# A change to a kernel

A Trainium2 kernel in Tile for eight cores. Each change is traced through the code before it is run; then its result is given, and at the end why.

## The inputs

From the reference program:

~~~python
D_MODEL = 1024
BATCH = 1
SEQ = 4096
DEPTH = 1
CHUNK = 64
EPS = 1e-6
DN_HEADS = 4
DN_HEAD_DIM = 128
DN_WIDTH = DN_HEADS * DN_HEAD_DIM
CONV_K = 4
SW_HEADS = 8
SW_KV_HEADS = 2
SW_GROUP = SW_HEADS // SW_KV_HEADS
SW_HEAD_DIM = 64
SW_WIDTH = SW_HEADS * SW_HEAD_DIM
SW_KV_WIDTH = SW_KV_HEADS * SW_HEAD_DIM
WINDOW = 128
WINDOW_CHUNKS = WINDOW // CHUNK
ROPE_THETA = 10000.0
D_MIX = DN_WIDTH + SW_WIDTH
IN_SPLITS = (DN_WIDTH, DN_WIDTH, DN_WIDTH, DN_WIDTH, DN_HEADS, DN_HEADS,
             SW_WIDTH, SW_KV_WIDTH, SW_KV_WIDTH, SW_WIDTH)
IN_COLS = int(sum(IN_SPLITS))
IN_OFFSETS = [int(o) for o in np.cumsum(IN_SPLITS)[:-1]]
kernel_name = "hybrid_gated_deltanet_swa_sink_sandwich"
_drawn_inputs = setup_float32
def setup_float32(seed: int = 0) -> dict:
    key = jax.random.key(0)
    ks = jax.random.split(key, 12)
    x = jax.random.normal(ks[0], (BATCH, SEQ, D_MODEL), jnp.float32)
    pre_norm_w = 1.0 + 0.05 * jax.random.normal(ks[1], (DEPTH, D_MODEL), jnp.float32)
    w_in = jax.random.normal(ks[2], (DEPTH, D_MODEL, IN_COLS), jnp.float32) * D_MODEL ** -0.5
    conv_w = jax.random.normal(ks[3], (DEPTH, CONV_K, 3 * DN_WIDTH), jnp.float32) * CONV_K ** -0.5
    a_init = jax.random.uniform(ks[4], (DEPTH, DN_HEADS), jnp.float32, 1.0, 16.0)
    dn_a_log = jnp.log(a_init)
    dt = jnp.exp(jax.random.uniform(ks[5], (DEPTH, DN_HEADS), jnp.float32,
                                    np.log(1e-3), np.log(1e-1)))
    dn_dt_bias = dt + jnp.log(-jnp.expm1(-dt))
    dn_out_norm_w = 1.0 + 0.05 * jax.random.normal(ks[6], (DEPTH, DN_HEAD_DIM), jnp.float32)
    sw_sinks = 0.5 * jax.random.normal(ks[7], (DEPTH, SW_HEADS), jnp.float32)
    w_out = jax.random.normal(ks[8], (DEPTH, D_MIX, D_MODEL), jnp.float32) * D_MIX ** -0.5
    post_norm_w = 1.0 + 0.05 * jax.random.normal(ks[9], (DEPTH, D_MODEL), jnp.float32)
    return {"x": x, "pre_norm_w": pre_norm_w, "w_in": w_in, "conv_w": conv_w,
            "dn_a_log": dn_a_log, "dn_dt_bias": dn_dt_bias, "dn_out_norm_w": dn_out_norm_w,
            "sw_sinks": sw_sinks, "w_out": w_out, "post_norm_w": post_norm_w}
def setup_float32(seed=0):
    import zlib
    import numpy as np
    out = dict(_drawn_inputs(seed))
    spreads = {}
    factors = {'sw_sinks': 64.0}
    for name, (base, spread) in spreads.items():
        noise = np.random.default_rng([zlib.crc32(name.encode()), seed]).standard_normal(out[name].shape)
        drawn = base * np.exp(spread * noise) if base else spread * noise
        out[name] = __import__('jax').numpy.asarray(drawn.astype(out[name].dtype))
    for name, factor in factors.items():
        out[name] = (out[name] * factor).astype(out[name].dtype)
    return out
def setup_inputs():
    return {k: jnp.asarray(v).astype(jnp.bfloat16) for k, v in setup_float32(0).items()}
~~~

## The kernel

This version passes the check below. Parts that the changes do not touch are left out, as marked.

~~~python
from contextlib import ExitStack
import ml_dtypes
import numpy as np
from concourse import bass, mybir
from concourse.replica_groups import get_cc_xor_peer_info
BF = mybir.dt.bfloat16
F32 = mybir.dt.float32
A = mybir.AluOpType
AF = mybir.ActivationFunctionType
AX = mybir.AxisListType
T = 256
NW = 2
HALO = 64
W0 = 3
D = 1024
NEG = -1.0e30
LEVELS = ((1, 2), (2, 8), (8, 32), (32, 128))
C_Q, C_K, C_V, C_ZA, C_BA, C_QB, C_KB, C_VB, C_ZB = 0, 512, 1024, 1536, 2048, 2056, 2568, 2696, 2824
ALL = [list(range(8))]
def input_shard_spec():
    return {}
def _const_f32():
    i = np.arange(128)
    tri = (i[:, None] <= i[None, :]).astype(np.float32)
    return tri
# ... lines 26 to 47 left out
def _const_trig():
    pos = np.arange(-HALO, 4096, dtype=np.float64)
    p = np.arange(128) % 32
    ang = (10000.0 ** (-p * 2.0 / 64.0))[:, None] * pos[None, :]
    return np.stack([np.cos(ang), np.sin(ang)], 1).astype(ml_dtypes.bfloat16)
def kernel(tc, ins, outs):
    nc = tc.nc
    with ExitStack() as es:
        _body(tc, nc, es, ins, outs)
class _Engine:
    def __init__(self, sch, name, eng):
        self._s, self._n, self._e = sch, name, eng
    def __getattr__(self, fn):
        f = getattr(self._e, fn)
        if fn in ("dma_start", "preload_act_table_set"):
            if fn != "dma_start":
                self._s.clk[self._n] += 1283.0
            return f
        def call(*a, **k):
            r = f(*a, **k)
            self._s.note(self._n, fn, a, k)
            return r
        return call
class _Schedule:
    def __init__(self, nc, psum):
        self.clk = {"PE": 0.0, "ACT": 0.0, "DVE": 0.0, "POOL": 0.0}
        self.PE = _Engine(self, "PE", nc.tensor)
        self.ACT = _Engine(self, "ACT", nc.scalar)
        self.DVE = _Engine(self, "DVE", nc.vector)
        self.POOL = _Engine(self, "POOL", nc.gpsimd)
        self.psum, self.ring, self.nps = psum, [None] * 8, 0
        self.wr, self.touch, self.flags, self.fin = {}, {}, {}, 0.0
    def ptile(self, shape, dt=F32, tag=None):
        p = self.psum.tile(shape, dt, name="ps", tag="ps")
        i = self.nps % 8
        self.nps += 1
        if self.ring[i] is not None:
            self.wr[p.tensor.name if hasattr(p, "tensor") else p.name] = [(0, 1 << 30, self.touch.get(self.ring[i], 0.0))]
        self.ring[i] = p.name
        return p
    @staticmethod
    def _span(ap):
        if not isinstance(ap.offset, int):
            return 0, 1 << 30
        ps = max(1, ap.ap[0][0])
        lo = ap.offset % ps if ps > 1 else ap.offset
        return lo, lo + sum(st_ * (n - 1) for st_, n in list(ap.ap)[1:]) + 1
    def put(self, ap, t):
        lo, hi = self._span(ap)
        L = self.wr.setdefault(ap.tensor.name, [])
        L[:] = [e for e in L if not (lo <= e[0] and e[1] <= hi)] + [(lo, hi, t)]
    def note(self, eng, fn, a, k):
        aps = [v for v in list(a) + list(k.values()) if hasattr(v, "tensor") and hasattr(v, "ap")]
        outs_ = [k["out"] if "out" in k else a[0]] + ([k["accum_out"]] if k.get("accum_out") is not None else [])
# ... lines 102 to 131 left out
    def _is_psum(v):
        return v.tensor.name.startswith("ps_") or v.tensor.name == "ps"
    def wait_flag(self, f):
        yield ("flag", f)
    def set_flag(self, f):
        self.flags[f] = max(self.fin, self.clk["PE"])
    def run(self, *gens):
        live = [[self.clk["PE"], g, i] for i, g in enumerate(gens)]
        def when(e):
            r = e[0]
            if callable(r):
                r = r()
                if r is not None:
                    e[0] = r
            return r
        while live:
# ... lines 148 to 155 left out
            if ok:
                e = min(ok, key=lambda q: q[1][2])[1]
            else:
                r, e = min(cand, key=lambda q: (q[0], q[1][2]))
                self.clk["PE"] = max(now, r)
# ... lines 161 to 163 left out
            except StopIteration:
                e[1] = None
                live.remove(e)
                continue
            if y is None:
                e[0] = max(self.fin, self.clk["PE"])
            elif y[0] == "free":
# ... lines 171 to 173 left out
            elif y[0] == "flag":
                e[0] = lambda f=y[1]: self.flags.get(f)
            else:
                kids = [[self.clk["PE"], g, e[2]] for g in y[1]]
                i = live.index(e)
                live[i:i] = kids
                def joined(kids=kids):
                    return self.clk["PE"] if all(q[1] is None for q in kids) else None
                e[0] = joined
FREE = ("free",)
def _body(tc, nc, es, ins, outs):
    cst = es.enter_context(tc.sbuf_pool(name="cst", bufs=1))
    wk = es.enter_context(tc.sbuf_pool(name="wk", bufs=1))
    pools = {n: es.enter_context(tc.psum_pool(name="ps" + n, bufs=b)) for n, b in (("A", 8),)}
    x, w_in = ins["x"], ins["w_in"]
    out = outs[0]
    SP = nc.sync
    sch = _Schedule(nc, pools["A"])
    PE, ACT, DVE, POOL, ptile = sch.PE, sch.ACT, sch.DVE, sch.POOL, sch.ptile
    wait_flag, set_flag, run = sch.wait_flag, sch.set_flag, sch.run
    pid = nc.partition_id()
    NC = T // 64
    groups = {"fn": None, "prev": [], "cur": [], "load": None}
    sets = {False: "natural_log_exp_and_others", True: "silu_and_others"}
    def _after(late, early):
        tc.add_manual_dep(late.ins, early.ins.name, mybir.DependencyInfo(mybir.DependencyClass.NoSync, mybir.DependencyReason.DATA), reason="act table")
    def lx(out_, in_, func, **kw):
        G = groups
        silu = func == AF.Silu
        if silu != G["fn"]:
            G["fn"] = silu
            G["prev"], G["cur"] = G["cur"], []
            G["load"] = ACT.preload_act_table_set(sets[silu])
            for p_ in G["prev"]:
                _after(G["load"], p_)
        r_ = ACT.activation(out_, in_, func, **kw)
        _after(r_, G["load"])
        G["cur"].append(r_)
        return r_
    def load_x(w):
        t0 = w * 8 * T
        h = wk.tile([64, D], BF, name="UK" if w else "UQ")
        m = [wk.tile([128, D], BF, name="yo" if w else "xn", bufs=2) for _ in range(T // 128)]
        for t in range(T // 128):
            SP.dma_start(out=m[t][:], in_=x[0, bass.ds(pid * T + (t0 + t * 128), 128), :])
        if w == 0:
            SP.dma_start(out=h[:], in_=x[0, bass.ds((pid * T + (4096 - HALO)) % 4096, HALO), :])
        else:
            SP.dma_start(out=h[:], in_=x[0, bass.ds(pid * T + (t0 - HALO), HALO), :])
        return h, m
# ... lines 224 to 232 left out
    W = cst.tile([128, 8, 3336], BF, name="W")
    wv = w_in[0].rearrange("(k p) c -> p k c", p=128)
    def load_w(c0, c1):
        SP.dma_start(out=W[:, :, c0:c1], in_=wv[:, :, c0:c1])
    nm = 12
    cm = cst.tile([128, nm, 128], BF, name="cm")
    vec = cst.tile([64, 128], BF, name="vec")
# ... lines 240 to 245 left out
    hm = cst.tile([64, 1], F32, name="hm")
# ... lines 247 to 252 left out
    ab = cst.tile([128, 8], BF, name="ab")
    SP.dma_start(out=ab[:, 0:4], in_=ins["dn_a_log"][0, :].partition_broadcast(128))
    SP.dma_start(out=ab[:, 4:8], in_=ins["dn_dt_bias"][0, :].partition_broadcast(128))
    load_w(C_V, C_ZA)
    load_w(C_BA, C_BA + 8)
    cf = cst.tile([128, 128], F32, name="cf")
# ... lines 259 to 262 left out
    dup = [(cm[:, 6 + 2 * g, :], cm[:, 7 + 2 * g, :]) for g in range(2)]
    rfull = cm[:, 10, :]
    ones_b = cm[:, 11, :]
    pv = ptile([128, 64], BF)
    PE.transpose(pv[:], vec[:], ident[0:64, 0:64])
    vecT = cst.tile([128, 64], F32, name="vecT")
    DVE.tensor_copy(vecT[:], pv[:])
    wpre, cw, wn = vecT[:, 0:8], vecT[:, 8:56], vecT[:, 56:57]
    epc = cst.tile([128, 4], F32, name="epc")
    DVE.memset(epc[:, 0:1], 1e-6)
    DVE.memset(epc[:, 1:2], 1.28e-10)
    DVE.memset(epc[:, 2:3], 1.0)
    eps6, epso, one = epc[:, 0:1], epc[:, 1:2], epc[:, 2:3]
    diag = cst.tile([128, 12, 4, 128], BF, name="diag")
    for ct in (4, 5, 6, 7, 0, 1, 2, 3, 8, 9, 10, 11):
        (DVE if ct in (4, 5) else POOL).tensor_tensor(out=diag[:, ct], in0=ident.unsqueeze(1).to_broadcast([128, 4, 128]),
                           in1=cw.rearrange("p (i c) -> p c i", c=12)[:, ct, :].unsqueeze(2).to_broadcast([128, 4, 128]), op=A.mult)
    def late_consts():
        load_w(C_ZA, C_BA)
        load_w(C_ZB, 3336)
        load_w(C_QB, C_ZB)
        for w in range(NW):
            tb = wk.tile([128, 2, HALO + T], BF, name="trb", bufs=2)
            SP.dma_start(out=tb[:], in_=t_t[:, :, bass.ds(pid * T + w * 8 * T, HALO + T)])
            trig.append(tb)
        fmf = cst.tile([1, 128], F32, name="fmf")
        SP.dma_start(out=fmf[:], in_=t_fm[bass.ds(pid, 1), :, :].rearrange("a p f -> p (a f)"))
        sk = cst.tile([128, 4], BF, name="sk")
# ... lines 291 to 293 left out
        DVE.memset(ev[:, 0, 0:512], 0)
        for t_ in qbd:
            DVE.memset(t_[:], 0)
        DVE.tensor_copy(sink[:], sk[:])
        DVE.tensor_copy(fmb[:], fmf[:])
        DVE.tensor_copy(dtb[:], ab[:, 4:8])
        lx(nea[:], ab[:, 0:4], AF.Exp)
        DVE.tensor_scalar(out=nea[:], in0=nea[:], scalar1=-1.0, scalar2=None, op0=A.mult)
    trig = []
    wpost = cst.tile([128, D], BF, name="wpost")
    ev = cst.tile([128, 9, 1024], BF, name="ev")
    fmb = cst.tile([1, 128], BF, name="fmb")
    sink = cst.tile([128, 4], F32, name="sink")
    dtb = cst.tile([128, 4], F32, name="dtb")
    nea = cst.tile([128, 4], F32, name="nea")
    qbd = [cst.tile([128, NC, 2, 64], BF, name=f"qbd{i}") for i in range(2)]
    def rstd_of(ss, np_, scale):
        l = wk.tile([128, 1], F32, name="rl", bufs=4)
        lx(l[0:np_, :], ss, AF.Ln, scale=scale, bias=eps6[0:np_, :])
        r = wk.tile([128, 1], F32, name="rr", bufs=4)
        lx(r[0:np_, :], l[0:np_, :], AF.Exp, scale=-0.5)
        return r
    st = [dict() for _ in range(NW)]
    def norm_x(w):
        h, m = xt[w]
        S = st[w]
        S["xs"] = tuple((m[t][:], 128, HALO + t * 128) for t in range(T // 128)) + ((h[:], 64, 0),)
        for src, np_, off in S["xs"]:
            junk = wk.tile([128, D], BF, name="snd")
            ss = wk.tile([128, 1], F32, name="ss", bufs=4)
            ACT.activation(junk[0:np_, :], src, AF.Square, accum_out=ss[0:np_, :])
            r = rstd_of(ss[0:np_, :], np_, 1.0 / D)
            if off == 0 and w == 0:
                DVE.tensor_scalar(out=r[0:64, :], in0=r[0:64, :], scalar1=hm[:], scalar2=None, op0=A.mult)
            DVE.tensor_scalar(out=src, in0=src, scalar1=r[0:np_, :], scalar2=None, op0=A.mult)
    def trans_x(w):
        S = st[w]
        hT = wk.tile([128, 8, HALO + T], BF, name="hT", bufs=2)
        S["hT"] = hT
        for src, np_, off in S["xs"]:
            p = ptile([128, 8, 128], BF)
            for k in range(8):
                PE.transpose(p[:, k, 0:np_], src[:, k * 128:(k + 1) * 128], ident[0:np_, 0:np_])
            DVE.tensor_tensor(out=hT[:, :, off:off + np_], in0=p[:, :, 0:np_], in1=wpre.unsqueeze(2).to_broadcast([128, 8, np_]), op=A.mult)
            yield FREE
    def proj(hT, c0, lo, n, tag="B"):
        p = ptile([128, 512], F32, tag)
        for k in range(8):
            PE.matmul(p[:, 0:n], lhsT=W[:, k, c0:c0 + 128], rhs=hT[:, k, lo:lo + n], start=(k == 0), stop=(k == 7))
        return p
    def front_dn(w, raw, hook=None):
        S = st[w]
        hT = S["hT"]
        KQ = wk.tile([128, 4, 2, T], BF, name="KQ", bufs=2)
        VT = wk.tile([128, 4, T], BF, name="VT", bufs=2)
        S["KQ"], S["VT"] = KQ, VT
        def conv(item):
            ct, kind, h, xs = item
            pc = ptile([128, 512], F32, "C")
            for i in range(4):
                PE.matmul(pc[:, 0:T], lhsT=diag[:, ct, i, :], rhs=xs[:, i:i + T], start=(i == 0), stop=(i == 3))
            dst = VT[:, h, :] if kind == 2 else KQ[:, h, kind, :]
            if raw:
                (DVE.tensor_copy if h % 2 else ACT.copy)(dst, pc[:, 0:T])
            else:
                lx(dst, pc[:, 0:T], AF.Silu)
        pend = []
        for c0, kind in ((C_K, 0), (C_Q, 1), (C_V, 2)):
            for h in range(4):
                if hook and (kind, h) == (1, 2):
                    yield from hook()
                p = proj(hT, c0 + h * 128, HALO - 3, T + 3)
                xs = wk.tile([128, T + 4], BF, name="xs", bufs=3)
                (ACT.copy if h % 2 else DVE.tensor_copy)(xs[:, 0:T + 3], p[:, 0:T + 3])
                pend.append(((c0 + h * 128) // 128, kind, h, xs))
                if len(pend) > 1:
                    conv(pend.pop(0))
                yield FREE
        conv(pend.pop(0))
        yield FREE
    def silu_dn(w):
        S = st[w]
        for h in range(4):
            kq = S["KQ"][:, h].rearrange("p a t -> p (a t)")
            lx(kq, kq, AF.Silu)
        for h in range(0, 4, 2):
            vt = S["VT"][:, h:h + 2, :]
            lx(vt, vt, AF.Silu)
        yield FREE
    def front_z(w):
        S = st[w]
        hT = S["hT"]
        za = wk.tile([128, 4, T], BF, name="za", bufs=2)
        zb = wk.tile([128, 4, T], BF, name="zb", bufs=2)
        S["za"], S["zb"] = za, zb
        for c0, z in ((C_ZA, za), (C_ZB, zb)):
            for h in range(4):
                p = proj(hT, c0 + h * 128, HALO, T)
                (DVE.tensor_copy if h % 2 else ACT.copy)(z[:, h, :], p[:, 0:T])
                yield FREE
    def silu_z(w):
        S = st[w]
        for z in (S["za"], S["zb"]):
            lx(z[:], z[:], AF.Silu)
        set_flag(("z", w))
    def front_sw(w, tag):
        S = st[w]
        hT, tb = S["hT"], trig[w]
        n = HALO + T
        p = proj(hT, C_KB, 0, n, tag)
        kc = wk.tile([128, 2, HALO + T], BF, name="qc0")
        for cs in range(2):
            DVE.tensor_tensor(out=kc[:, cs, :], in0=p[:, 0:n], in1=tb[:, cs, :], op=A.mult)
        yield FREE
        vb = wk.tile([128, NC, 128], BF, name="vb", bufs=2)
        S["vb"] = vb
        p = ptile([128, 512], F32, tag)
        for c in range(NC):
            for k in range(8):
                PE.matmul(p[:, c * 128:(c + 1) * 128], lhsT=hT[:, k, c * 64:c * 64 + 128], rhs=W[:, k, C_VB:C_VB + 128], start=(k == 0), stop=(k == 7))
        ACT.copy(vb[:].rearrange("p c d -> p (c d)"), p[:])
        yield FREE
        kr = wk.tile([128, 2, HALO + T], BF, name="kr", bufs=2)
        S["kr"] = kr
        for g in range(2):
            d, r = dup[g]
            p = ptile([128, 512], F32, tag)
            PE.matmul(p[:, 0:n], lhsT=d, rhs=kc[:, 0, :], start=True, stop=False)
            PE.matmul(p[:, 0:n], lhsT=r, rhs=kc[:, 1, :], start=False, stop=True)
            ACT.copy(kr[:, g, :], p[:, 0:n])
            yield FREE
        S["ob"] = wk.tile([128, 4, T], BF, name="ob", bufs=2)
        set_flag(("sw", w))
    def swa_lane(w, lane):
        yield from wait_flag(("sw", w))
        S = st[w]
        hT, tb, kr, vb, ob = S["hT"], trig[w], S["kr"], S["vb"], S["ob"]
        tag = "BC"[lane]
        R = 1800.0
        for p4 in (lane, lane + 2):
            g = p4 // 2
            p = proj(hT, C_QB + p4 * 128, HALO, T, tag)
            qc = wk.tile([128, 2, T], BF, name=f"qc{lane}")
            for cs in range(2):
                DVE.tensor_tensor(out=qc[:, cs, :], in0=p[:, 0:T], in1=tb[:, cs, HALO:HALO + T], op=A.mult)
            yield
            p2 = ptile([128, T], F32, tag)
            PE.matmul(p2[:], lhsT=ident, rhs=qc[:, 0, :], start=True, stop=False)
            PE.matmul(p2[:], lhsT=rfull, rhs=qc[:, 1, :], start=False, stop=True)
            qb_ = qbd[lane]
            for hh in range(2):
                sl = slice(hh * 64, hh * 64 + 64)
                ACT.copy(qb_[sl, :, hh, :], p2[sl].rearrange("p (c t) -> p c t", t=64))
            yield
            ps = ptile([128, NC, 128], F32, tag)
            for c in range(NC):
                firstc = w == 0 and c == 0
                PE.matmul(ps[:, c, :], lhsT=qb_[:, c].rearrange("p h t -> p (h t)"), rhs=kr[:, g, c * 64:c * 64 + 128], start=True, stop=not firstc)
                if firstc:
                    PE.matmul(ps[:, c, :], lhsT=ones_b[0:1, :], rhs=fmb[:], start=False, stop=True)
            mx = wk.tile([128, NC], F32, name=f"mx{lane}")
            DVE.tensor_reduce(out=mx[:], in_=ps[:], op=A.max, axis=AX.X)
            skc = sink[:, p4:p4 + 1].to_broadcast([128, NC])
            nmx = wk.tile([128, NC], F32, name=f"nmx{lane}")
            DVE.scalar_tensor_tensor(out=nmx[:], in0=mx[:], scalar=0.125, in1=skc, op0=A.mult, op1=A.max)
            DVE.tensor_scalar(out=nmx[:], in0=nmx[:], scalar1=-1.0, scalar2=None, op0=A.mult)
            pe = wk.tile([128, NC, 128], BF, name=f"pe{lane}")
            sm = wk.tile([128, NC], F32, name=f"sm{lane}")
            for c in range(NC):
                lx(pe[:, c, :], ps[:, c, :], AF.Exp, scale=0.125, bias=nmx[:, c:c + 1], accum_out=sm[:, c:c + 1])
            es_ = wk.tile([128, NC], F32, name=f"es_{lane}")
            lx(es_[:], nmx[:], AF.Exp, bias=sink[:, p4:p4 + 1])
            yield
            DVE.tensor_tensor(out=es_[:], in0=es_[:], in1=sm[:], op=A.add)
            ri = wk.tile([128, NC], F32, name=f"ri{lane}")
            DVE.reciprocal(ri[:], es_[:])
            for c in range(NC):
                DVE.tensor_scalar(out=pe[:, c, :], in0=pe[:, c, :], scalar1=ri[:, c:c + 1], scalar2=None, op0=A.mult)
            yield
            pt = ptile([128, NC, 2, 64], BF, tag)
            for c in range(NC):
                PE.transpose(pt[:, c].rearrange("p h t -> p (h t)"), pe[:, c, :], ident)
            pT = wk.tile([128, NC, 2, 64], BF, name=f"pT{lane}")
            ACT.copy(pT[:].rearrange("p a h t -> p (a h t)"), pt[:].rearrange("p a h t -> p (a h t)"))
            yield
            for hh in range(2):
                po = ptile([128, NC, 64], F32, tag)
                sl = slice(hh * 64, hh * 64 + 64)
                for c in range(NC):
                    PE.matmul(po[sl, c, :], lhsT=vb[:, c, g * 64:(g + 1) * 64], rhs=pT[:, c, hh, :], start=True, stop=True)
                ACT.copy(ob[sl, p4, :], po[sl].rearrange("p c t -> p (c t)"))
            yield FREE
        set_flag(("lane", w, lane))
    NU = T // 128
    NT = 4 * NU
    def dn_gates(w):
        S = st[w]
        hT, KQ = S["hT"], S["KQ"]
        ksq = wk.tile([128, 4, T], BF, name="snd")
        qsq = wk.tile([128, 4, T], BF, name="qsq", bufs=2)
        S["qsq"] = qsq
        DVE.tensor_tensor(out=ksq[:], in0=KQ[:, :, 0], in1=KQ[:, :, 0], op=A.mult)
        pm = ptile([128, 64])
        for u in range(NU):
            for k in range(8):
                PE.matmul(pm[:, u * 8:u * 8 + 8], lhsT=hT[:, k, HALO + u * 128:HALO + (u + 1) * 128], rhs=W[:, k, C_BA:C_BA + 8], start=(k == 0), stop=(k == 7))
        ps = ptile([128, 64])
        for h in range(4):
            for u in range(NU):
                PE.matmul(ps[:, h * NU + u:h * NU + u + 1], lhsT=ksq[:, h, u * 128:(u + 1) * 128], rhs=ones_b[:, 0:1], start=True, stop=True)
        z = wk.tile([128, 2, 4, NU], F32, name=f"z_{w}")
        pmv = pm[:, 0:8 * NU].rearrange("p (u a h) -> p a h u", u=NU, a=2)
        DVE.tensor_tensor(out=z[:, 0], in0=pmv[:, 1], in1=dtb[:].unsqueeze(2).to_broadcast([128, 4, NU]), op=A.add)
        DVE.tensor_scalar(out=z[:, 1], in0=pmv[:, 0], scalar1=-1.0, scalar2=None, op0=A.mult)
        e = wk.tile([128, 2, 4, NU], F32, name=f"e_{w}")
        DVE.scalar_tensor_tensor(out=e[:], in0=z[:], scalar=-1.0, in1=z[:], op0=A.mult, op1=A.max)
        lx(e[:], e[:], AF.Exp, scale=-1.0)
        lx(e[:], e[:], AF.Ln, bias=one)
        sp = wk.tile([128, 2, 4, NU], F32, name=f"sp_{w}")
        DVE.scalar_tensor_tensor(out=sp[:], in0=z[:], scalar=0.0, in1=e[:], op0=A.max, op1=A.add)
        g = wk.tile([128, 4, NU], F32, name=f"g_{w}")
        DVE.tensor_tensor(out=g[:], in0=sp[:, 0], in1=nea[:].unsqueeze(2).to_broadcast([128, 4, NU]), op=A.mult)
        ls = wk.tile([128, NT], F32, name=f"ls_{w}")
        lx(ls[:], ps[:, 0:NT], AF.Ln, bias=eps6)
        lc = wk.tile([128, NT], F32, name=f"lc_{w}")
        DVE.tensor_tensor(out=lc[:], in0=sp[:, 1].rearrange("p h u -> p (h u)"), in1=ls[:], op=A.add)
        vs = wk.tile([128, NT], F32, name=f"vs_{w}")
        lx(vs[:], ls[:], AF.Exp, scale=0.5)
        yield
        pg = ptile([128, 64])
        gf = g[:].rearrange("p h u -> p (h u)")
        PE.matmul(pg[:, 0:NT], lhsT=tri, rhs=gf, start=True, stop=True)
        PE.matmul(pg[:, 32:32 + NT], lhsT=ones_f, rhs=gf, start=True, stop=True)
        eG = wk.tile([128, NT], F32, name=f"eG_{w}")
        lx(eG[:], pg[:, 0:NT], AF.Exp)
        gl = wk.tile([128, NT], F32, name=f"gl_{w}")
        lx(gl[:], pg[:, 32:32 + NT], AF.Exp)
        bj = wk.tile([128, NT], F32, name=f"bj_{w}")
        DVE.tensor_tensor(out=bj[:], in0=pg[:, 0:NT], in1=lc[:], op=A.add)
        DVE.tensor_scalar(out=bj[:], in0=bj[:], scalar1=-1.0, scalar2=None, op0=A.mult)
        ct = wk.tile([128, NT], F32, name=f"ct_{w}")
        DVE.tensor_tensor(out=ct[:], in0=pg[:, 32:32 + NT], in1=bj[:], op=A.add)
        lx(ct[:], ct[:], AF.Exp)
        for h in range(4):
            POOL.tensor_tensor(out=qsq[:, h], in0=KQ[:, h, 1], in1=KQ[:, h, 1], op=A.mult)
        yield FREE
        set_flag(("gates", w))
        S.update(g=g, vs=vs, eG=eG, gl=gl, bj=bj, ct=ct)
    def dn_tok(w):
        S = st[w]
        KQ, VT = S["KQ"], S["VT"]
        pk = ptile([128, NT, 128], BF)
        pv_ = ptile([128, NT, 128], BF)
        for h in range(4):
            for u in range(NU):
                PE.transpose(pk[:, h * NU + u, :], KQ[:, h, 0, u * 128:(u + 1) * 128], ident)
        for h in range(4):
            for u in range(NU):
                PE.transpose(pv_[:, h * NU + u, :], VT[:, h, u * 128:(u + 1) * 128], ident)
        ke = wk.tile([128, NT, 128], BF, name="ke", bufs=1)
        kt = wk.tile([128, NT, 128], BF, name="kt")
        vp = wk.tile([128, NT, 128], BF, name="vp")
        def bc(t):
            return t[:].unsqueeze(2).to_broadcast([128, NT, 128])
        DVE.tensor_tensor(out=ke[:], in0=pk[:], in1=bc(S["eG"]), op=A.mult)
        DVE.tensor_tensor(out=kt[:], in0=pk[:], in1=bc(S["ct"]), op=A.mult)
        DVE.tensor_tensor(out=vp[:], in0=pv_[:], in1=bc(S["vs"]), op=A.mult)
        S.update(ke=ke, kt=kt, vp=vp)
        yield FREE
    def dn_intra(w):
        S = st[w]
        KQ, g, bj = S["KQ"], S["g"], S["bj"]
        EG = wk.tile([128, NT, 128], BF, name="EG")
        DC = wk.tile([128, NT, 128], BF, name="DC", bufs=1)
        UK = wk.tile([128, NT, 128], BF, name="UK")
        UQ = wk.tile([128, NT, 128], BF, name="UQ")
        qe = EG
        S.update(UK=UK, UQ=UQ, qe=qe)
        gf = g[:].rearrange("p h u -> p (h u)")
        for q in range(NT // 4):
            pg = ptile([128, 4, 128])
            for j in range(4):
                n = q * 4 + j
                PE.matmul(pg[:, j, :], lhsT=gf[:, n:n + 1].to_broadcast([128, 128]), rhs=tri, start=(j == 0), stop=True, skip_group_check=True)
            lx(EG[:, q * 4:q * 4 + 4, :], pg[:], AF.Exp)
            PE.matmul(pg[:], lhsT=ident, rhs=negm.unsqueeze(1).to_broadcast([128, 4, 128]), start=False, stop=True, skip_group_check=True)
            for j in range(4):
                n = q * 4 + j
                lx(DC[:, n, :], pg[:, j, :], AF.Exp, bias=bj[:, n:n + 1])
            yield FREE
        set_flag(("intra", w))
        for n2 in range(NT // 2):
            pk = ptile([128, 2, 2, 128])
            for j in range(2):
                h, u = divmod(n2 * 2 + j, NU)
                us = slice(u * 128, (u + 1) * 128)
                PE.matmul(pk[:, j], lhsT=KQ[:, h, 0, us], rhs=KQ[:, h, :, us], start=True, stop=True)
            for a, ua in enumerate((UK, UQ)):
                DVE.tensor_tensor(out=ua[:, n2 * 2:n2 * 2 + 2, :], in0=pk[:, :, a], in1=DC[:, n2 * 2:n2 * 2 + 2, :], op=A.mult)
            yield FREE
        for h in range(4):
            DVE.tensor_tensor(out=qe[:, h * NU:(h + 1) * NU, :], in0=KQ[:, h, 1, :].rearrange("p (u t) -> p u t", t=128), in1=EG[:, h * NU:(h + 1) * NU, :], op=A.mult)
    def dn_inv(w):
        S = st[w]
        UK = S["UK"]
        V = [None] * (NT // 4)
        ib = ident.unsqueeze(1).to_broadcast([128, 4, 128])
        def mm4(lhs, rhs):
            p = ptile([128, 4, 128])
            for j in range(4):
                PE.matmul(p[:, j, :], lhsT=lhs(j), rhs=rhs(j), start=True, stop=True)
            return p
        kcn = [None] * (NT // 4)
        def inv_part(q, w=w):
            s = slice(q * 4, q * 4 + 4)
            def newt():
                return wk.tile([128, 4, 128], BF, name=f"vv{q}", bufs=4)
            def mkum(l):
                um = wk.tile([128, 4, 128], BF, name=f"um{q}", bufs=2)
                DVE.tensor_tensor(out=um[:], in0=UK[:, s, :], in1=lvm[l].unsqueeze(1).to_broadcast([128, 4, 128]), op=A.mult)
                return um
            u0, un = mkum(0), mkum(1)
            v = newt()
            DVE.tensor_tensor(out=v[:], in0=ib, in1=u0[:], op=A.subtract)
            p = mm4(lambda j: u0[:, j, :], lambda j: ident)
            vt = newt()
            DVE.tensor_tensor(out=vt[:], in0=ib, in1=p[:], op=A.subtract)
            yield
# ... lines 622 to 646 left out
            kcn[q] = wk.tile([128, 4, 128], BF, name=f"kcn{q}")
# ... lines 648 to 651 left out
    def dn_scan(w):
        S = st[w]
        V, kcn, vp, kt, UQ, qe, gl = (S[k] for k in ("V", "kcn", "vp", "kt", "UQ", "qe", "gl"))
        ol = wk.tile([128, 4, T], BF, name="ol", bufs=2)
        qf = wk.tile([128, 4, T], BF, name="qf", bufs=2)
        S.update(ol=ol, qf=qf)
        SP_ = [None] * 4
        def scan_head(h, w=w):
            sp = None
            for u in range(NU):
                n = h * NU + u
                q, j = divmod(n, 4)
                us = slice(u * 128, (u + 1) * 128)
                pw = ptile([128, 2, 128])
                if u == 0:
                    PE.matmul(pw[:, 0, :], lhsT=V[q][:, j, :], rhs=vp[:, n, :], start=True, stop=True)
                    PE.matmul(pw[:, 1, :], lhsT=kcn[q][:, j, :], rhs=ident, start=True, stop=True)
                else:
                    PE.matmul(pw[:, 0, :], lhsT=V[q][:, j, :], rhs=vp[:, n, :], start=True, stop=False)
                    PE.matmul(pw[:, 0, :], lhsT=kcn[q][:, j, :], rhs=sp[:, 0, :], start=False, stop=True)
                    PE.matmul(pw[:, 1, :], lhsT=kcn[q][:, j, :], rhs=sp[:, 1, :], start=True, stop=True)
                wt = wk.tile([128, 2, 128], BF, name=f"wt{h}")
                ACT.copy(wt[:], pw[:])
                yield
                pn = ptile([128, 2, 128])
                PE.matmul(pn[:], lhsT=kt[:, n, :], rhs=wt[:], start=True, stop=True)
                sn = wk.tile([128, 2, 128], BF, name=f"sn{h}", bufs=2)
                if u == 0:
                    DVE.tensor_copy(sn[:, 0, :], pn[:, 0, :])
                    DVE.scalar_tensor_tensor(out=sn[:, 1, :], in0=ident, scalar=gl[:, n:n + 1], in1=pn[:, 1, :], op0=A.mult, op1=A.add)
                else:
                    DVE.scalar_tensor_tensor(out=sn[:], in0=sp[:], scalar=gl[:, n:n + 1], in1=pn[:], op0=A.mult, op1=A.add)
                pq = ptile([128, 2, 128])
                for a in range(2):
                    lhs = None if (u == 0 and a == 0) else (ident if u == 0 else sp[:, a, :])
                    if lhs is not None:
                        PE.matmul(pq[:, a, :], lhsT=lhs, rhs=qe[:, n, :], start=True, stop=False)
                    PE.matmul(pq[:, a, :], lhsT=wt[:, a, :], rhs=UQ[:, n, :], start=lhs is None, stop=True)
                ACT.copy(ol[:, h, us], pq[:, 0, :])
                ACT.copy(qf[:, h, us], pq[:, 1, :])
                sp = SP_[h] = sn
                yield
        yield ("fork", [scan_head(h) for h in range(4)])
        snd = S["snd"] = wk.tile([128, 2, 4, 128], BF, name="snd")
        pt = ptile([128, 4, 128], BF)
        for h in range(4):
            PE.transpose(pt[:, h, :], SP_[h][:, 1, :], ident)
            DVE.tensor_copy(snd[:, 0, h, :], SP_[h][:, 0, :])
        ACT.copy(snd[:, 1], pt[:])
        set_flag(("scan", w))
        yield FREE
    def exchange(w):
        S = st[w]
        with tc.collective(replica_groups=ALL, shared_outs=[ev[:, 1:9, :]], sems=1) as cc:
            (recv,) = cc.sems
            inc = cc.remote_dma_broadcast_einops(ev[:, 1:9, :], S["snd"][:].rearrange("p a h e -> p (a h e)"), remote_sem=recv, repeat="R p f -> S p R f")
            cc.wait_inc(recv, inc, acquire=[ev[:, 1:9, :]])
        t = sch.flags[("scan", w)] + 11000.0
        sch.put(ev[:, 1:9, :], t)
        yield ("at", t)
    def chain(w, tag="B"):
        S = st[w]
        def chain_half(hf, w=w):
            fs = slice(hf * 256, hf * 256 + 256)
            for r in range(8):
                p = ptile([128, 256])
                PE.matmul(p[:], lhsT=ident, rhs=ev[:, r + 1, fs], start=True, stop=True, skip_group_check=True)
                for h in range(hf * 2, hf * 2 + 2):
                    hs = slice(h * 128, (h + 1) * 128)
                    PE.matmul(p[:, h * 128 - hf * 256:h * 128 - hf * 256 + 128], lhsT=ev[:, r + 1, 512 + h * 128:512 + (h + 1) * 128], rhs=ev[:, r, hs], start=False, stop=True, skip_group_check=True)
                (DVE.tensor_copy if hf else ACT.copy)(ev[:, r + 1, fs], p[:])
                yield
        yield ("fork", [chain_half(0), chain_half(1)])
        si = wk.tile([128, 4, 128], BF, name="si", bufs=2)
        DVE.tensor_copy(si[:].rearrange("p h e -> p (h e)"), ev[:, bass.ds(pid, 1), 0:512].rearrange("p a f -> p (a f)"))
        if w + 1 < NW:
            DVE.tensor_copy(ev[:, 0, 0:512], ev[:, 8, 0:512])
        S["si"] = si
        set_flag(f"chain{w}")
    def dn_out(w, tag="B"):
        S = st[w]
        ol, qf, si, za, qsq = (S[k] for k in ("ol", "qf", "si", "za", "qsq"))
        oa = wk.tile([128, 4, T], BF, name="oa", bufs=2)
        S["oa"] = oa
        def out_part(hp, w=w):
            hs = slice(hp * 2, hp * 2 + 2)
            p = ptile([128, 2, T])
            for j in range(2):
                PE.matmul(p[:, j, :], lhsT=si[:, hp * 2 + j, :], rhs=qf[:, hp * 2 + j, :], start=True, stop=True)
            o = wk.tile([128, 2, T], BF, name=f"o{hp}")
            DVE.tensor_tensor(out=o[:], in0=p[:], in1=ol[:, hs, :], op=A.add)
            o2 = wk.tile([128, 2, T], BF, name=f"o2{hp}")
            ACT.activation(o2[:], o[:], AF.Square, scale=float(128.0 ** -0.5))
            DVE.scalar_tensor_tensor(out=o2[:], in0=qsq[:, hs, :], scalar=1.28e-4, in1=o2[:], op0=A.mult, op1=A.add)
            yield
            pr = ptile([128, 2, T])
            PE.matmul(pr[:], lhsT=ones_b, rhs=o2[:], start=True, stop=True)
            lx(pr[:], pr[:], AF.Ln, bias=epso)
            lx(o2[:], pr[:], AF.Exp, scale=-0.5)
            DVE.scalar_tensor_tensor(out=o[:], in0=o[:], scalar=wn, in1=o2[:], op0=A.mult, op1=A.mult)
            DVE.tensor_tensor(out=oa[:, hs, :], in0=o[:], in1=za[:, hs, :], op=A.mult)
            yield
        yield ("fork", [out_part(0), out_part(1)])
    def load_res(w):
        if w == 0:
            r = [wk.tile([128, D], BF, name="xn", bufs=2)[:] for _ in range(NU)]
        else:
            kq = wk.tile([128, 4, 2, T], BF, name="KQ", bufs=2)[:].rearrange("p h a t -> p (h a t)")
            r = [kq[:, t * D:(t + 1) * D] for t in range(NU)]
        for t in range(NU):
            SP.dma_start(out=r[t], in_=x[0, bass.ds(pid * T + (w * 8 * T + t * 128), 128), :])
        st[w]["xr"] = r
    def outproj(w, tag="B"):
        yield from wait_flag(("lane", w, 0))
        yield from wait_flag(("lane", w, 1))
        S = st[w]
        oa, ob = S["oa"], S["ob"]
        DVE.tensor_tensor(out=ob[:], in0=ob[:], in1=S["zb"][:], op=A.mult)
        for t in range(NU):
            ts_ = slice(t * 128, (t + 1) * 128)
            xr = S["xr"][t]
            yo = wk.tile([128, D], BF, name="yo", bufs=2)
            ps = []
            ss = wk.tile([128, 2], F32, name="ss2", bufs=4)
            for c in range(2):
                p = ptile([128, 512], F32, tag)
                for k in range(8):
                    src = ob if k >= 4 else oa
                    PE.matmul(p[:], lhsT=src[:, k % 4, ts_], rhs=W[:, k, c * 512:(c + 1) * 512], start=(k == 0), stop=(k == 7))
                ACT.activation(yo[:, c * 512:(c + 1) * 512], p[:], AF.Square, accum_out=ss[:, c:c + 1])
                ps.append(p)
            s1 = wk.tile([128, 1], F32, name="s1", bufs=4)
            DVE.tensor_tensor(out=s1[:], in0=ss[:, 0:1], in1=ss[:, 1:2], op=A.add)
            r = rstd_of(s1[:], 128, 1.0 / D)
            for c in range(2):
                cs = slice(c * 512, (c + 1) * 512)
                DVE.scalar_tensor_tensor(out=yo[:, cs], in0=ps[c][:], scalar=r[:], in1=wpost[:, cs], op0=A.mult, op1=A.mult)
                DVE.tensor_tensor(out=yo[:, cs], in0=yo[:, cs], in1=xr[:, cs], op=A.add)
            emit_out(w, t, yo)
            yield FREE
    eo = nc.dram_tensor("eo_land", [NW * NU, 8, 128, D], BF)
    def emit_out(w, t, yo):
        land = eo[w * NU + t]
        with tc.collective(replica_groups=ALL, shared_outs=[land], sems=1, stream="out", alternate_barrier_sems=True) as cc:
            (recv,) = cc.sems
            for arm in tc.SwitchCoreId([mybir.EngineType.Pool, mybir.EngineType.SP], n=512):
                r = arm.logical % 8
                if r:
                    pi = get_cc_xor_peer_info(arm.logical, r, node_id_4=arm.node_id_4)
                    cc.remote_dma(land[r], yo[:], remote_sem=recv, pid=pi.peer_pid, routing_id=pi.peer_routing_id, dma_engine_mask=pi.peer_dma_mask)
                else:
                    cc.wait_entry_barrier(synchronizes=[])
                    tot = sum(get_cc_xor_peer_info(arm.logical + q, q, node_id_4=arm.node_id_4).peer_dma_mask.bit_count() for q in range(1, 8))
                    cc.wait_inc(recv, tot, acquire=[land])
                    for q in range(8):
                        t0 = w * 8 * T + q * T + t * 128
                        SP.dma_start(out=out[0, t0:t0 + 128, :], in_=yo[:] if q == 0 else land[q])
    def flow0():
        yield from trans_x(0)
        yield from front_dn(0, False, lambda: trans_x(1))
        load_res(0)
        set_flag("dn0")
        yield from dn_gates(0)
        yield from dn_tok(0)
        yield from dn_intra(0)
        yield from dn_inv(0)
        yield from dn_scan(0)
        yield from exchange(0)
        yield from chain(0)
        yield from wait_flag(("z", 0))
        yield from dn_out(0)
        set_flag("dn_out0")
        yield from outproj(0)
    def flow1():
        yield from wait_flag("dn0")
        yield from front_dn(1, True)
        SP.dma_start(out=W[:, :, 0:D], in_=ins["w_out"][0].rearrange("(k p) c -> p k c", p=128))
        set_flag("dn1")
        yield from wait_flag(("intra", 0))
        yield from silu_dn(1)
        yield from dn_gates(1)
        yield from wait_flag(("scan", 0))
        load_res(1)
        yield from dn_tok(1)
        yield from dn_intra(1)
        yield from dn_inv(1)
# ... lines 838 to 841 left out
        yield from wait_flag("dn_out0")
        yield from dn_out(1)
        yield from outproj(1)
    def flow2():
        yield from wait_flag("dn1")
        yield from front_z(0)
        silu_z(0)
        yield from front_z(1)
        silu_z(1)
        yield FREE
    def lane(i):
        yield from wait_flag("dn1")
        for w in range(NW):
            if i == 0:
                yield from front_sw(w, "A")
            yield from swa_lane(w, i)
# ... lines 858 to 862 left out
~~~

## The check

Each version is built for the chip and then run in the instruction-level simulator with its race detector on. The run must end, and the outputs must be finite and agree with the reference within bounds. A version can fail by a data race, a semaphore race, a deadlock, NaN or inf, wrong values, a read of memory that it has not written, or a refusal by the build. The simulator fills memory that was never written with NaN and refuses most reads of bytes that still belong to an earlier tile. Tile gives a tile its slot at its first write; tiles of one tag take their slots in the order in which the code first writes them, while other ready work may be reordered; a deadlock over slots is found when the kernel is built.

## Change 1, to the kernel above

~~~diff
--- before.py
+++ after.py
@@ -193,17 +193,16 @@
     wait_flag, set_flag, run = sch.wait_flag, sch.set_flag, sch.run
     pid = nc.partition_id()
     NC = T // 64
-    groups = {"fn": None, "prev": [], "cur": [], "load": None}
-    sets = {False: "natural_log_exp_and_others", True: "silu_and_others"}
+    groups = {"id": None, "prev": [], "cur": [], "load": None}
+    sets = {AF.Tanh: "exp_and_others", AF.Ln: "natural_log_exp_and_others"}
     def _after(late, early):
         tc.add_manual_dep(late.ins, early.ins.name, mybir.DependencyInfo(mybir.DependencyClass.NoSync, mybir.DependencyReason.DATA), reason="act table")
     def lx(out_, in_, func, **kw):
         G = groups
-        silu = func == AF.Silu
-        if silu != G["fn"]:
-            G["fn"] = silu
+        if func != G["id"]:
+            G["id"] = func
             G["prev"], G["cur"] = G["cur"], []
-            G["load"] = ACT.preload_act_table_set(sets[silu])
+            G["load"] = ACT.preload_act_table_set(sets[func])
             for p_ in G["prev"]:
                 _after(G["load"], p_)
         r_ = ACT.activation(out_, in_, func, **kw)
@@ -266,7 +265,8 @@
     pv = ptile([128, 64], BF)
     PE.transpose(pv[:], vec[:], ident[0:64, 0:64])
     vecT = cst.tile([128, 64], F32, name="vecT")
-    DVE.tensor_copy(vecT[:], pv[:])
+    DVE.tensor_copy(vecT[:, 0:8], pv[:, 0:8])
+    DVE.tensor_scalar(out=vecT[:, 8:57], in0=pv[:, 8:57], scalar1=0.5, scalar2=None, op0=A.mult)
     wpre, cw, wn = vecT[:, 0:8], vecT[:, 8:56], vecT[:, 56:57]
     epc = cst.tile([128, 4], F32, name="epc")
     DVE.memset(epc[:, 0:1], 1e-6)
@@ -297,7 +297,7 @@
         DVE.tensor_copy(sink[:], sk[:])
         DVE.tensor_copy(fmb[:], fmf[:])
         DVE.tensor_copy(dtb[:], ab[:, 4:8])
-        lx(nea[:], ab[:, 0:4], AF.Exp)
+        ACT.activation(nea[:], ab[:, 0:4], AF.Exp)
         DVE.tensor_scalar(out=nea[:], in0=nea[:], scalar1=-1.0, scalar2=None, op0=A.mult)
     trig = []
     wpost = cst.tile([128, D], BF, name="wpost")
@@ -311,7 +311,7 @@
         l = wk.tile([128, 1], F32, name="rl", bufs=4)
         lx(l[0:np_, :], ss, AF.Ln, scale=scale, bias=eps6[0:np_, :])
         r = wk.tile([128, 1], F32, name="rr", bufs=4)
-        lx(r[0:np_, :], l[0:np_, :], AF.Exp, scale=-0.5)
+        ACT.activation(r[0:np_, :], l[0:np_, :], AF.Exp, scale=-0.5)
         return r
     st = [dict() for _ in range(NW)]
     def norm_x(w):
@@ -353,10 +353,9 @@
             for i in range(4):
                 PE.matmul(pc[:, 0:T], lhsT=diag[:, ct, i, :], rhs=xs[:, i:i + T], start=(i == 0), stop=(i == 3))
             dst = VT[:, h, :] if kind == 2 else KQ[:, h, kind, :]
-            if raw:
-                (DVE.tensor_copy if h % 2 else ACT.copy)(dst, pc[:, 0:T])
-            else:
-                lx(dst, pc[:, 0:T], AF.Silu)
+            th = wk.tile([128, T], F32, name=f"o2{h % 2}")
+            lx(th[:], pc[:, 0:T], AF.Tanh)
+            DVE.scalar_tensor_tensor(out=dst, in0=th[:], scalar=1.0, in1=pc[:, 0:T], op0=A.add, op1=A.mult)
         pend = []
         for c0, kind in ((C_K, 0), (C_Q, 1), (C_V, 2)):
             for h in range(4):
@@ -371,30 +370,19 @@
                 yield FREE
         conv(pend.pop(0))
         yield FREE
-    def silu_dn(w):
-        S = st[w]
-        for h in range(4):
-            kq = S["KQ"][:, h].rearrange("p a t -> p (a t)")
-            lx(kq, kq, AF.Silu)
-        for h in range(0, 4, 2):
-            vt = S["VT"][:, h:h + 2, :]
-            lx(vt, vt, AF.Silu)
-        yield FREE
     def front_z(w):
         S = st[w]
         hT = S["hT"]
         za = wk.tile([128, 4, T], BF, name="za", bufs=2)
         zb = wk.tile([128, 4, T], BF, name="zb", bufs=2)
         S["za"], S["zb"] = za, zb
-        for c0, z in ((C_ZA, za), (C_ZB, zb)):
+        for c0, z in ((C_ZB, zb), (C_ZA, za)):
             for h in range(4):
                 p = proj(hT, c0 + h * 128, HALO, T)
-                (DVE.tensor_copy if h % 2 else ACT.copy)(z[:, h, :], p[:, 0:T])
+                th = wk.tile([128, T], F32, name=f"o{h % 2}")
+                lx(th[:], p[:, 0:T], AF.Tanh, scale=0.5)
+                DVE.scalar_tensor_tensor(out=z[:, h, :], in0=th[:], scalar=1.0, in1=p[:, 0:T], op0=A.add, op1=A.mult)
                 yield FREE
-    def silu_z(w):
-        S = st[w]
-        for z in (S["za"], S["zb"]):
-            lx(z[:], z[:], AF.Silu)
         set_flag(("z", w))
     def front_sw(w, tag):
         S = st[w]
@@ -460,15 +448,15 @@
             pe = wk.tile([128, NC, 128], BF, name=f"pe{lane}")
             sm = wk.tile([128, NC], F32, name=f"sm{lane}")
             for c in range(NC):
-                lx(pe[:, c, :], ps[:, c, :], AF.Exp, scale=0.125, bias=nmx[:, c:c + 1], accum_out=sm[:, c:c + 1])
+                ACT.activation(pe[:, c, :], ps[:, c, :], AF.Exp, scale=0.125, bias=nmx[:, c:c + 1], accum_out=sm[:, c:c + 1])
             es_ = wk.tile([128, NC], F32, name=f"es_{lane}")
-            lx(es_[:], nmx[:], AF.Exp, bias=sink[:, p4:p4 + 1])
+            ACT.activation(es_[:], nmx[:], AF.Exp, bias=sink[:, p4:p4 + 1])
             yield
             DVE.tensor_tensor(out=es_[:], in0=es_[:], in1=sm[:], op=A.add)
             ri = wk.tile([128, NC], F32, name=f"ri{lane}")
             DVE.reciprocal(ri[:], es_[:])
             for c in range(NC):
-                DVE.tensor_scalar(out=pe[:, c, :], in0=pe[:, c, :], scalar1=ri[:, c:c + 1], scalar2=None, op0=A.mult)
+                DVE.tensor_scalar(out=pe[:, c, :], in0=pe[:, c, :], scalar1=ri[:, c:c + 1], scalar2=0.5, op0=A.mult, op1=A.mult)
             yield
             pt = ptile([128, NC, 2, 64], BF, tag)
             for c in range(NC):
@@ -507,7 +495,7 @@
         DVE.tensor_scalar(out=z[:, 1], in0=pmv[:, 0], scalar1=-1.0, scalar2=None, op0=A.mult)
         e = wk.tile([128, 2, 4, NU], F32, name=f"e_{w}")
         DVE.scalar_tensor_tensor(out=e[:], in0=z[:], scalar=-1.0, in1=z[:], op0=A.mult, op1=A.max)
-        lx(e[:], e[:], AF.Exp, scale=-1.0)
+        ACT.activation(e[:], e[:], AF.Exp, scale=-1.0)
         lx(e[:], e[:], AF.Ln, bias=one)
         sp = wk.tile([128, 2, 4, NU], F32, name=f"sp_{w}")
         DVE.scalar_tensor_tensor(out=sp[:], in0=z[:], scalar=0.0, in1=e[:], op0=A.max, op1=A.add)
@@ -518,22 +506,22 @@
         lc = wk.tile([128, NT], F32, name=f"lc_{w}")
         DVE.tensor_tensor(out=lc[:], in0=sp[:, 1].rearrange("p h u -> p (h u)"), in1=ls[:], op=A.add)
         vs = wk.tile([128, NT], F32, name=f"vs_{w}")
-        lx(vs[:], ls[:], AF.Exp, scale=0.5)
+        ACT.activation(vs[:], ls[:], AF.Exp, scale=0.5)
         yield
         pg = ptile([128, 64])
         gf = g[:].rearrange("p h u -> p (h u)")
         PE.matmul(pg[:, 0:NT], lhsT=tri, rhs=gf, start=True, stop=True)
         PE.matmul(pg[:, 32:32 + NT], lhsT=ones_f, rhs=gf, start=True, stop=True)
         eG = wk.tile([128, NT], F32, name=f"eG_{w}")
-        lx(eG[:], pg[:, 0:NT], AF.Exp)
+        ACT.activation(eG[:], pg[:, 0:NT], AF.Exp)
         gl = wk.tile([128, NT], F32, name=f"gl_{w}")
-        lx(gl[:], pg[:, 32:32 + NT], AF.Exp)
+        ACT.activation(gl[:], pg[:, 32:32 + NT], AF.Exp)
         bj = wk.tile([128, NT], F32, name=f"bj_{w}")
         DVE.tensor_tensor(out=bj[:], in0=pg[:, 0:NT], in1=lc[:], op=A.add)
         DVE.tensor_scalar(out=bj[:], in0=bj[:], scalar1=-1.0, scalar2=None, op0=A.mult)
         ct = wk.tile([128, NT], F32, name=f"ct_{w}")
         DVE.tensor_tensor(out=ct[:], in0=pg[:, 32:32 + NT], in1=bj[:], op=A.add)
-        lx(ct[:], ct[:], AF.Exp)
+        ACT.activation(ct[:], ct[:], AF.Exp)
         for h in range(4):
             POOL.tensor_tensor(out=qsq[:, h], in0=KQ[:, h, 1], in1=KQ[:, h, 1], op=A.mult)
         yield FREE
@@ -575,11 +563,11 @@
             for j in range(4):
                 n = q * 4 + j
                 PE.matmul(pg[:, j, :], lhsT=gf[:, n:n + 1].to_broadcast([128, 128]), rhs=tri, start=(j == 0), stop=True, skip_group_check=True)
-            lx(EG[:, q * 4:q * 4 + 4, :], pg[:], AF.Exp)
+            ACT.activation(EG[:, q * 4:q * 4 + 4, :], pg[:], AF.Exp)
             PE.matmul(pg[:], lhsT=ident, rhs=negm.unsqueeze(1).to_broadcast([128, 4, 128]), start=False, stop=True, skip_group_check=True)
             for j in range(4):
                 n = q * 4 + j
-                lx(DC[:, n, :], pg[:, j, :], AF.Exp, bias=bj[:, n:n + 1])
+                ACT.activation(DC[:, n, :], pg[:, j, :], AF.Exp, bias=bj[:, n:n + 1])
             yield FREE
         set_flag(("intra", w))
         for n2 in range(NT // 2):
@@ -747,7 +735,7 @@
             pr = ptile([128, 2, T])
             PE.matmul(pr[:], lhsT=ones_b, rhs=o2[:], start=True, stop=True)
             lx(pr[:], pr[:], AF.Ln, bias=epso)
-            lx(o2[:], pr[:], AF.Exp, scale=-0.5)
+            ACT.activation(o2[:], pr[:], AF.Exp, scale=-0.5)
             DVE.scalar_tensor_tensor(out=o[:], in0=o[:], scalar=wn, in1=o2[:], op0=A.mult, op1=A.mult)
             DVE.tensor_tensor(out=oa[:, hs, :], in0=o[:], in1=za[:, hs, :], op=A.mult)
             yield
@@ -828,7 +816,6 @@
         SP.dma_start(out=W[:, :, 0:D], in_=ins["w_out"][0].rearrange("(k p) c -> p k c", p=128))
         set_flag("dn1")
         yield from wait_flag(("intra", 0))
-        yield from silu_dn(1)
         yield from dn_gates(1)
         yield from wait_flag(("scan", 0))
         load_res(1)
@@ -845,9 +832,7 @@
     def flow2():
         yield from wait_flag("dn1")
         yield from front_z(0)
-        silu_z(0)
         yield from front_z(1)
-        silu_z(1)
         yield FREE
     def lane(i):
         yield from wait_flag("dn1")
~~~

### Trace

1. Hunks in diff order.
 - `groups`/`sets`/`lx`: the group key becomes the function itself. Only `AF.Tanh` and `AF.Ln` have sets, and the load waits for the previous group.
 - `vecT`: columns 0:8 are copied and 8:57 are scaled by 0.5; 57:64 are no longer written.
 - `late_consts`, `rstd_of`: Exp moves to plain `ACT.activation`.
 - `conv`: a new `th` tile [128, T] F32 under names `o20`/`o21`, a Tanh from PSUM, then a `scalar_tensor_tensor` into KQ/VT. `raw` goes unused.
 - `silu_dn` and `silu_z` are removed. `front_z` takes a `th` under `o0`/`o1`, computes zb before za, and sets `("z", w)` itself.
 - `swa_lane`: Exp is plain, and `pe` is scaled by `ri` and 0.5.
 - `dn_gates`, `dn_intra`, `out_part`: Exp is plain, Ln stays in `lx`.
 - `flow1`, `flow2`: the calls to the removed helpers go.

2. Table sets. Can `lx` be called with a key missing from `sets`? The printed `lx` calls left are Ln in `rstd_of`, two Ln in `dn_gates`, Ln in `out_part`, and Tanh in `conv` and `front_z`. Both keys exist. Parts of `late_consts` and `dn_inv` are marked as left out; no further call is shown. Is Exp valid at any point between loads? The Trainium skill's ScalarE page lists tanh in `exp_and_others` along with exp, and both exp and ln in `natural_log_exp_and_others`. Exp may therefore float freely between the two kinds of group. For an Exp ahead of the first preload, the same page says that the compiler back end puts a load before each activation that needs one. Square, used without `lx` as before, is not grouped at all.

3. Halved weights. Let c be the true convolution. `cw = vecT[:, 8:56]` is halved and `diag` is built from it in BF, an exact power-of-two scaling. So pc = c/2, th = tanh(c/2), and dst = (th + 1)·c/2 = c·sigmoid(c) = silu(c). For c = 2: pc = 1, th = 0.7616, dst = 1.7616, and silu(2) = 1.7616. Both windows use the same `diag`, and flow1 no longer calls `silu_dn(1)`, so no second Silu is applied.

4. Halving 8:57 also covers column 56, which is `wn`. Is the output norm then off by two? In `front_z`, p is unscaled, th = tanh(p/2), and z = (th + 1)·p = 2·silu(p). `out_part` computes `o*wn*o2`, then times `za`: (wn/2)·(2·silu) restores the product. The RMS is taken from `o` before `wn`, so it is untouched. zb is doubled too. `outproj` multiplies `ob` by `zb`, and `ob` comes from `pe` after `scalar2=0.5`, so the factors cancel. The row sum `sm` is accumulated by Exp before the 0.5, so `ri` stays correct. The large sinks go through `nmx` = -max(0.125·mx, sink), so Exp arguments stay at or below zero.

5. Unwritten bytes. Does anything read `vecT[:, 57:64]`, now without a writer? `wpre` is 0:8, `cw` is 8:56 and `wn` is 56:57, which end at 57. `pv` is still read from the bank after the transpose; 0:8 and 8:57 are written before `diag` uses them. No printed reader goes beyond 57.

6. Operand legality. `scalar_tensor_tensor` in `conv` has in0 = `th` in SBUF F32 and in1 = PSUM `pc`: one PSUM tensor input, which the VectorE rule permits. Its output is BF in SBUF. In `front_z` the same form reads `p`. The `tensor_scalar` on `pv` reads bf16 from PSUM, which is a read and is allowed at any dtype. In the lane, scalar1 is a [128, 1] F32 pointer and scalar2 an immediate; the two-pointer dtype rule is not involved.

7. Sizes. `th` is 256·4 = 1024 bytes per partition. `o`/`o2` in `out_part` are 2·256·2 = 1024 bytes. The tags share slots of equal size, so SBUF does not grow.

8. Slot order on `o20`/`o21` (bufs 1). front_dn(0), first trip: th for h = 0 takes `o20`, is written by Tanh and read by the next DVE instruction. h = 1 takes `o21`; h = 2 takes `o20` again after that read. The last trips, kind 2 with h = 2 and 3, repeat this. front_dn(1) starts after flag `dn0`. `out_part(0)` for window 0 follows `wait_flag(("z", 0))`, and flow2 sets that only after `dn1`, which follows front_dn(1). So every `th` here is read before the first `o2` is requested. That tag has a clean sequence.

9. Slot order on `o0`/`o1`. Here front_z(1) is not ordered against dn_out(0) by a flag, since dn_out(0) waits only for `("z", 0)`. `out_part` holds `o` across its `yield`. Could front_z(1) emit a Tanh into `o0` in that gap? Then the Tanh would wait for `o` to be released. The later Ln in `out_part` would open a new group, whose load follows that Tanh, and `o` is released only after an operation that needs this Ln. That would be a cycle, found at the build. So the question is emission order.

10. The order comes from `run`, whose printed rule takes the lowest index among ready generators; parts of `run` and the final `run` call are left out. After `dn1`, flow2 has 16 projections, each 8 matmuls of 256 columns: about 8·109 ns = 0.9 us, some 14 us in all, each trip yielding FREE. Before dn_out(0), flow0 must pass gates, tok, intra, the multi-level inverse and two scan chunks of two dependent stages. It then waits in `exchange` until `flags[("scan", 0)] + 11000`, followed by eight serial `chain` links. Those dependent stages leave PE gaps, and flow2 has no latency of its own to wait for. front_dn(1), 12 trips of about 1.3 us, is also filler during gates to inverse. So front_z(1) most likely ends well before dn_out(0) begins; no printed line enforces it.

11. dn_out(1) against front_z(1): lines 838 to 841 of flow1 are left out. front_z(1) precedes `("z", 1)`, and dn_out(1) also waits for `dn_out0`, later still by step 10.

12. Other cycles from the new alternation of Ln and Tanh. A load waits for earlier-emitted activations only. A cycle needs an earlier Tanh or Ln that waits for a later release. `pc`, `p` and `pr` in PSUM are consumed before the next yield; `th` also. The `rl` tiles are read by the next Exp. Only the case in step 9 has that shape.

13. Removed waits. `silu_dn` held one FREE yield and no flag; `dn_gates(1)` still follows `("intra", 0)`. KQ, VT, za and zb are now written by DVE before their readers, and Tile's tracking covers Tanh and DVE both reading one PSUM bank. `("z", w)` is set at the end of `front_z`, after both loops, hence after both z tiles are emitted.

14. Weighing. The algebra closes in every branch, the operands are legal, and no new read lacks a writer. The riskiest new access is `th` under `o0`/`o1` in front_z(1) beside dn_out(0); `t = sch.flags[("scan", w)] + 11000.0` and the chain behind it make the overlap unlikely. The forecast is a pass, with a slot deadlock at the build as the remaining danger.

Verdict before the run: it passes the check (chance of passing: 79 in 100).

### Result

The version deadlocked.

~~~text
concourse.bass_interp.DeadlockException: Deadlock detected!
Tile o1_2102 (needed by I-2103, InstActivation from kernel.py::67) is waiting for a slot of tag 'o1' (without tag= or offset=, a tile's tag is its name) of pool 'wk' (bufs=1); all of that tag's slots are held by o1_2055.
Tile o0_2121 (needed by I-2122, InstActivation from kernel.py::67) is waiting for a slot of tag 'o0' (without tag= or offset=, a tile's tag is its name) of pool 'wk' (bufs=1); all of that tag's slots are held by o0_2047.
If the tiles on a line above must be live at the same time, raise bufs= for their tag or give some of them another tag.
Core 0, ins I-2104, InstTensorScalarPtr from kernel.py::67 deadlocked waiting for instruction I-2103, InstActivation from kernel.py::67 to complete in instruction I-2104
Core 0, ins I-2123, InstTensorScalarPtr from kernel.py::67 deadlocked waiting for instruction I-2122, InstActivation from kernel.py::67 to complete in instruction I-2123
Core 0, ins I-2126, InstLoadActFuncSet from kernel.py::205 deadlocked waiting for instruction I-2103, InstActivation from kernel.py::67 to start in instruction I-2126
Core 0, ins I-2126, InstLoadActFuncSet from kernel.py::205 deadlocked waiting for instruction I-2122, InstActivation from kernel.py::67 to start in instruction I-2126
Core 0, ins I-2127, InstActivation from kernel.py::67 deadlocked waiting for instruction I-2126, InstLoadActFuncSet from kernel.py::205 to start in instruction I-2127
Core 0, ins I-2142, InstActivation from kernels/tile_own_4
~~~

## Trying a fix

Step 9 found it: th tiles o1_2102 and o0_2121 want slots held by out_part's o1_2055 and o0_2047; load I-2126 must follow Tanh I-2103 and I-2122, and Ln I-2127 follows the load. The repair keeps front_z's Tanh off these slots, using its own PSUM tile instead.

~~~diff
--- before.py
+++ after.py
@@ -380,7 +380,7 @@
             for h in range(4):
                 p = proj(hT, c0 + h * 128, HALO, T)
-                th = wk.tile([128, T], F32, name=f"o{h % 2}")
-                lx(th[:], p[:, 0:T], AF.Tanh, scale=0.5)
-                DVE.scalar_tensor_tensor(out=z[:, h, :], in0=th[:], scalar=1.0, in1=p[:, 0:T], op0=A.add, op1=A.mult)
+                DVE.tensor_copy(z[:, h, :], p[:, 0:T])
+                lx(p[:, 0:T], p[:, 0:T], AF.Tanh, scale=0.5)
+                DVE.scalar_tensor_tensor(out=z[:, h, :], in0=p[:, 0:T], scalar=1.0, in1=z[:, h, :], op0=A.add, op1=A.mult)
                 yield FREE
         set_flag(("z", w))
~~~

The Tanh of front_z now needs only p, whose uses all precede the yield, so it cannot wait for out_part. No SBUF is added, and the last operation has one PSUM input. conv may keep o20 and o21, since flag dn1 puts both front_dn calls before dn_out(0). The projection is rounded to BF before the product, as in the original kernel, while Tanh stays F32. The remaining risk is a second slot cycle from the changed emission order, which weighs little. Chance of passing: 86 in 100.

The patched version passed the check.

The run confirms that the build and the simulated run end, with outputs within bounds; it was not run on a chip, and it does not test `conv`'s slots apart. The patch cures the fault for the check. "So it cannot wait for out_part" is too wide: `p` can wait in the PSUM ring for an `out_part` tile, whose uses are emitted earlier. It gives up the F32 projection in the product. Separate tags for `th`, one for each value of `h % 2`, would also separate the slots, but their 2048 bytes per partition would have to be freed from other tiles first, since the pools already take nearly all of the about 208 KiB.

## Why change 1 failed

A tag's tiles take its slots in the order of their first writes, so when all slots of the tag are held (here `bufs=1`), a tile whose last read is not yet emitted blocks a later tile of that tag. The message shows the held slots, and the printed `_after(G["load"], p_)` supplies the rest: a load waits for every activation that `lx` put in the previous group. The Ln of `out_part` waits for its load, and the last reads of `o` need that Ln's result, which closes the cycle. The message does not name the windows; that front_z(1) met dn_out(0) is inferred from the wait for `("z", 0)`. The earlier kernel had no `th` in `front_z`; its ungrouped copies wrote `z` straight from `p`, so it had no such pair.

On a chip. The build stops while the instructions are being ordered, so no program exists and nothing reaches a chip.

The trace in hindsight. Step 9 built the exact cycle; step 10 then dismissed it with "So front_z(1) most likely ends well before dn_out(0) begins". That rested on a time estimate, although the same step admits "no printed line enforces it". It took flow2 for free filler, but `ok` is chosen by lowest index in the printed line `min(ok, key=lambda q: q[1][2])`, and flow2 competes with flow1 and both lanes after `dn1`. Its projections need not be done when the chain ends.

Step 11's claim that `("z", 1)` guards dn_out(1) rests on no printed line, and its "later still by step 10" leans on the same estimate. Step 12's "Only the case in step 9 has that shape" is not shown by the runs: the patched version takes `th` off these slots in `front_z` for both windows, so it also changes the pair in step 11, and passes. Step 14 did name this the riskiest new access, but it repeated step 10's estimate, called the overlap unlikely and forecast a pass.

To carry over. When a change reuses the tag of a tile held across a `yield`, so that all its slots can be taken, and table loads wait for every activation of the previous group, look for something in the code that fixes the emission order of the two generators, such as a flag; an estimate of who finishes first does not close the question.
